# A change to a kernel

A Trainium2 kernel in raw Bass. Each change is traced through the code before it is run; then its result is given, and at the end why.

## The inputs

From the reference program:

~~~python
D_MODEL = 1024
BATCH = 1
SEQ = 256
DEPTH = 2
CTX_LEN = 256
GRID_W = 64
EPS = 1e-6
SSM_WIDTH = 512
SSM_GROUP = 16
SSM_GROUPS = SSM_WIDTH // SSM_GROUP
SSM_STATE = 64
DT_MIN = 0.001
DT_MAX = 0.1
RET_WIDTH = 512
RET_HEADS = 4
RET_HEAD_DIM = RET_WIDTH // RET_HEADS
RET_CHUNK = 128
ROPE_BASE = 10000.0
PEER_HEADS = 8
PEER_NKEYS = 128
PEER_EXPERTS = PEER_NKEYS * PEER_NKEYS
PEER_DKEY = 128
PEER_TOPK = 16
PEER_BLOCK = 128
IN_COLS = SSM_WIDTH + 4 * RET_WIDTH + 2 * D_MODEL
IN_SPLITS = (SSM_WIDTH, SSM_WIDTH + RET_WIDTH, SSM_WIDTH + 2 * RET_WIDTH,
             SSM_WIDTH + 3 * RET_WIDTH, SSM_WIDTH + 4 * RET_WIDTH,
             SSM_WIDTH + 4 * RET_WIDTH + D_MODEL)
kernel_name = "hybrid_s5_retention_peer_diffusion_trunk"
~~~

The reference program's inputs, by name, type and shape:

~~~text
x: float32 [1, 256, 1024]
c: float32 [1, 1024]
ctx: float32 [1, 256, 1024]
c_ctx: float32 [1024]
w_mod: float32 [2, 1024, 6144]
b_mod: float32 [2, 6144]
norm1_g: float32 [2, 1024]
norm2_g: float32 [2, 1024]
w_in: float32 [2, 1024, 4608]
ssm_B_re: float32 [2, 32, 64, 16]
ssm_B_im: float32 [2, 32, 64, 16]
ssm_C_re: float32 [2, 32, 16, 64]
ssm_C_im: float32 [2, 32, 16, 64]
ssm_D: float32 [2, 512]
ssm_lam_re_f: float32 [2, 32, 64]
ssm_lam_im_f: float32 [2, 32, 64]
ssm_log_dt_f: float32 [2, 32]
ssm_lam_re_b: float32 [2, 32, 64]
ssm_lam_im_b: float32 [2, 32, 64]
ssm_log_dt_b: float32 [2, 32]
w_ssm_glu: float32 [2, 512, 2048]
ret_decay_f: float32 [2, 4]
ret_decay_b: float32 [2, 4]
w_ret_up: float32 [2, 512, 1024]
w_out: float32 [2, 1024, 1024]
peer_w_q: float32 [2, 1024, 1024]
peer_sub_keys: float32 [2, 8, 2, 128, 64]
peer_u: float32 [2, 16384, 1024]
peer_v: float32 [2, 16384, 1024]
final_norm_g: float32 [1024]
~~~

## The kernel

This version passes the check below. Parts that the changes do not touch are left out, as marked.

~~~python
import math
from contextlib import ExitStack
import concourse.bass as bass
import numpy as np
from concourse import mybir
P = 128
DM = 1024
KD = DM // P
CTX, SEQ = 256, 256
TL = CTX + SEQ
DEPTH = 2
SSM = 512
NT = 16
CT = SSM // P
RH = 4
GRID_W = 64
EPS = 1e-6
NH, NK, TOPK = 8, 128, 16
# ... lines 19 to 21 left out
RING = 4
SLOT = 2048
# ... lines 24 to 29 stand in the diff
F32R = mybir.dt.float32r
BF16 = mybir.dt.bfloat16
# ... lines 32 to 36 left out
C_ID, C_ONES_D, C_STRIP, C_IOTA, C_PERM, C_I16, C_EPS, C_HPI = 0, 128, 256, 384, 512, 640, 656, 657
# ... lines 38 to 40 left out
C_N = 757
NG, T8 = 32, 8
NC = TL // T8
M_T, M_COS, M_SIN, M_N = 0, NC, NC + SEQ, NC + 2 * SEQ
# ... lines 45 to 50 left out
TWO_PI_IN = 6.283185
S_LR, S_RHO, S_RHI, S_RLO, S_BR, S_BI = range(6)
S_DT, S_TH, S_T0, S_T1, S_T2, S_COS, S_SIN, S_K, S_R = range(6, 15)
LANES = DEPTH * NG
# ... lines 55 to 62 left out
def next_mod(stage):
    return {("route", 0, 1): 0, ("route", 0, 0): 1}.get(stage)
# ... lines 65 to 71 stand in the diff
    return LAST if stage == ("route", 0, 1) else 0
def dense_tokens(l):
# ... lines 74 to 91 left out
BASE = first_units()
# ... lines 93 to 115 left out
def norms_before(st):
    return [s for s in STAGES if s[0] in ("norm1", "norm2", "final")].index(st)
# ... lines 118 to 122 left out
    def link(self, ins):
        self.mark(ins)
        self.eng.wait_ge(self.sem, self.value())
# ... lines 126 to 133 left out
def build_program(nc, a, until=None):
    stages = STAGES if until is None else STAGES[:until]
    ctx = ExitStack()
    with ctx:
        def sb(name, shape, dt=F32, on=ctx):
            return on.enter_context(nc.sbuf_tensor(name, shape, dt))
        def sem(name):
            return ctx.enter_context(nc.semaphore(name))
        lend = ExitStack()
        xT = sb("xT", [P, KD, TL], on=lend)
        lend.close()
        lend = ExitStack()
        hLo0 = sb("hLo0", [P, KD, TL], F32R, on=lend)
        lend.close()
        lend = ExitStack()
# ... lines 149 to 151 left out
        cst = sb("cst", [P, C_N])
        par = sb("par", [P, N_N])
        s5p = sb("s5p", [P, 6, LANES])
# ... lines 155 to 157 left out
        lend = ExitStack()
        ring = sb("ring", [P, RING, SLOT], on=lend)
        lend.close()
        elo = sb("elo", [P, RING, SLOT], F32R)
        mix = ExitStack()
        mcst = sb("mcst", [P, M_N], on=mix)
        cond0 = sb("cond0", [P, KD, 32], on=mix)
        mcol = sb("mcol", [P, 48], on=mix)
        lend = ExitStack()
        hT = sb("hT", [P, KD, TL], on=lend)
        lend.close()
        lend = ExitStack()
        hHi = sb("hHi", [P, KD, TL], F32R, on=lend)
# ... lines 171 to 176 stand in the diff
        vN = sb("vN", [P, TL // P, SSM], on=mix)
        kT = sb("kT", [P, RH, TL], on=mix)
        lend = ExitStack()
        pj = sb("pj", [P, 24, TL], on=lend)
        lend.close()
        lend = ExitStack()
        hiP = sb("hiP", [P, KD, TL], F32R, on=lend)
        loP = sb("loP", [P, KD, TL], F32R, on=lend)
        lend.close()
        lend = ExitStack()
# ... lines 187 to 189 left out
        lend = ExitStack()
# ... lines 191 to 206 left out
        pw = sb("pw", [P, 2, NG, 17], on=sub)
        r8 = sb("r8", [P, NG], on=sub)
        scr = sb("scr", [P, 4, TL], on=sub)
        phase = sb("phase", [P, NG, 17], on=sub)
# ... lines 211 to 222 stand in the diff
        late = ExitStack()
        mrowL = sb("mrowL", [P, 3 * DM], on=late)
        late.close()
# ... lines 226 to 229 left out
        unat = pj[:, 20:24, :].rearrange("p a b -> p (a b)").rearrange("p (g r c) -> p g r c", r=4, c=16)
        ynat = gst[:, 1, :, :].rearrange("p g c -> p (g c)").rearrange("p (t c) -> p t c", t=T8)
        pmag = tab[:, :, :, :].rearrange("p a g c -> p (a g c)")[:, 0:NG * 17].rearrange("p (a b) -> p a b", b=17)
# ... lines 233 to 320 left out
        ps = ctx.enter_context(nc.psum_tensor("ps", [P, 8, 512], F32))
# ... lines 322 to 325 left out
        mcst_in = sem("mcst_in")
        x_held = sem("x_held")
        x_low_back, x_half_back, x_back = sem("x_low_back"), sem("x_half_back"), sem("x_back")
        stored = sem("stored")
        used = [sem(f"used{s}") for s in range(RING)]
        dve_own, act_own = sem("dve_own"), sem("act_own")
        cond_zero, cond_ready, mod_row, mod_col, mod_done = sem("cond_zero"), sem("cond_ready"), sem("mod_row"), sem("mod_col"), sem("mod_done")
        mod_out = sem("mod_out")
        s5_lam, s5_angle, s5_trig = sem("s5_lam"), sem("s5_angle"), sem("s5_trig")
        pow_arg, pow_trig = sem("pow_arg"), sem("pow_trig")
        q_ready, g_ready, w_ps, w_copied = sem("q_ready"), sem("g_ready"), sem("w_ps"), sem("w_copied")
        k_ps, k_copied, kbar_ready, k_out, m_in = (
# ... lines 338 to 341 left out
        sq_ready, mean_ready, std_ready, h_ready = sem("sq_ready"), sem("mean_ready"), sem("std_ready"), sem("h_ready")
        h_scaled = sem("h_scaled")
        proj_out = sem("proj_out")
# ... lines 345 to 365 left out
        lo_ready, fwh_ready, fwl_ready, swh_ready, swl_ready = (
            sem("lo_ready"), sem("fwh_ready"), sem("fwl_ready"), sem("swh_ready"), sem("swl_ready"))
        h_rebuilt, x_again = sem("h_rebuilt"), sem("x_again")
        nat_ready, nat_low = sem("nat_ready"), sem("nat_low")
# ... lines 370 to 376 left out
        hL = pj[:, 0:KD, 0:CTX]
# ... lines 378 to 383 left out
        def arrived(eng, u, i=None, per=0):
            n = 16 * (u // RING + 1)
            eng.wait_ge(unit_in[u % RING], n if i is None else i * (16 * per // RING) + n)
        def unit_used(eng, u, i=None, per=0):
            n = u // RING + 1
            eng.wait_ge(used[u % RING], n if i is None else i * (per // RING) + n)
        def slot(u, k, n):
            return ring[:, u % RING, 0:k * n].rearrange("p (k n) -> p k n", n=n)
        CREDIT = {s.name: n for s, n in ((mod_row, 4), (gate_ready, 4), (gate_ps, 4), (w_ready, 2))}
# ... lines 393 to 401 stand in the diff
            return x.rearrange("p (c r) -> p c r", r=4)
        def front_high_at(k):
            return wA[:, :] if k % 2 else wX[:, 0, :]
# ... lines 405 to 419 left out
        def _(sp):
            sp.dma_start(cst[:, :], a["consts"]).then_inc(const_in, 16)
            sp.dma_start(par[:, :], a["params"]).then_inc(const_in, 16)
            sp.dma_start(xT[:, :, :], a["x_t"]).then_inc(const_in, 16)
            def load(u, src, i=None, per=0):
                n = u // RING
                if i is None:
                    if n >= 1:
                        sp.wait_ge(used[u % RING], n)
                else:
                    sp.wait_ge(used[u % RING], i * (per // RING) + n)
                w = src.shape[-1]
                sp.dma_start(ring[:, u % RING, 0:w], src).then_inc(unit_in[u % RING], 16)
# ... lines 433 to 440 left out
            def load_in(l, k, i=None):
                e, n = BASE[("experts", l, 0)] + k, units_before(("experts", l, 0)) + k - RING
                if i is not None:
                    sp.wait_ge(a_ready, i * RING + (n + 1))
                    src = a["experts"][l, bass.ds(i * RING + k, 1)].rearrange("o p n -> (o p) n")
                else:
# ... lines 447 to 450 left out
                    src = a["experts"][l, k]
                sp.dma_start(ring[:, e % RING, 0:DM], src[:, 0:DM]).then_inc(u_in[e % RING], 16)
            def load_out(l, k, i=None):
                e = BASE[("experts", l, 0)] + k
                sp.wait_ge(used[e % RING], e // RING if i is None else i + e // RING)
                src = a["experts"][l, k] if i is None else a["experts"][l, bass.ds(i * RING + k, 1)].rearrange("o p n -> (o p) n")
                sp.dma_start(ring[:, e % RING, DM:2 * DM], src[:, DM:2 * DM]).then_inc(unit_in[e % RING], 16)
# ... lines 458 to 472 left out
            for st in stages:
                kind, l, h = st
                u = BASE[st]
                if kind == "mod":
# ... lines 477 to 488 stand in the diff
                        sp.wait_ge(kbar_ready, n + 1)
                        scratch = a["k_scratch"][n]
                        sp.dma_start(scratch, kbar[:, :, :]).then_inc(k_out, 16)
                        sp.wait_ge(k_out, 16 * (n + 1))
                        for b in range(T8):
# ... lines 494 to 504 stand in the diff
                        if i + 1 < S5_ITER:
                            load(u + 4 * i + 4, a["s5_bc"][l, i + 1])
                        taps(i)
                        load(u + 4 * i + 3, a["w_side"][l, 3 * i + 2])
# ... lines 509 to 513 left out
                elif kind == "route":
                    stream(u, a["w_q"][l], WQ_UNITS)
                    if h == 1:
                        sp.wait_ge(h_ready, KD * (norms_before(("norm2", l, h)) + 1))
                        sp.dma_start(keys[:, :, :], a["keys"][l]).then_inc(keys_in, 16)
# ... lines 519 to 531 left out
                elif kind == "experts" and l < DEPTH - 1:
                    back = a["gate_scratch"].rearrange("m p n t -> p m n t")
                    load_in(l, RING)
                    for b in range(NEAR // BACK):
# ... lines 536 to 540 left out
                        sp.dma_start(gateA[:, :, s_, :], back[:, :, s_, :]).then_inc(gate_back, 16)
# ... lines 542 to 548 left out
                elif kind == "final":
                    sp.wait_ge(fin_ready, KD)
                    sp.dma_start(a["out"], fout[:, :, :]).then_inc(stored, 16)
                    sp.wait_ge(stored, 16)
        @block.gpsimd
        def _(pool):
            def gather(l, k):
                at = NK - gathers(l) + k
                pool.indirect_dma_start(gbuf[:, k % 2, :], None, a[f"expert_rows{l}"],
                                        bass.IndirectOffsetOnAxis(gidx[:, at:at + 1], 0)).then_inc(gather_in[k % 2], 16)
            for st in stages:
                kind, l, h = st
                if kind == "route":
                    p = passes_before(st)
                    if h:
                        pool.wait_ge(h_ready, KD * (norms_before(("norm2", l, h)) + 1))
                        for k in range(TOPK):
                            last = pool.memset(nth[:, k, :], float(k))
                        last.then_inc(nth_ready, 1)
                    if p + 1 == routes_by(l):
                        pool.wait_ge(h_ready, KD * (norms_before(("norm2", l, h)) + 1))
                        pool.dma_start(a["x_scratch"], xT[:, :, :]).then_inc(x_held, 16)
                elif kind == "gates":
                    gb, first = groups_before(st), NK - gathers(l)
                    idxT = peer_tiles(l)[1]
                    pool.wait_ge(gidx_ready, l + 1)
                    if l == DEPTH - 1:
# ... lines 576 to 581 left out
                    pool.wait_ge(x_held, 16 * (l + 1))
# ... lines 583 to 587 left out
                elif kind == "experts":
# ... lines 589 to 594 left out
                    pool.dma_start(xT[:, lo_, :], a["x_scratch"][:, lo_, :]).then_inc(x_low_back, 16)
                    pool.wait_ge(y_ready, l + 1)
                    pool.dma_start(xT[:, up_, mine], a["x_scratch"][:, up_, mine]).then_inc(x_half_back, 16)
# ... lines 598 to 605 stand in the diff
                    pool.dma_start(xT[:, :, :], a["x_t"]).then_inc(x_again, 16)
        @block.tensor
        def _(pe):
            pe.wait_ge(const_in, 48)
            def mm(out, w, x, start, stop, **k):
                return pe.matmul(out, w, x, start=start, stop=stop, **k)
# ... lines 612 to 617 left out
            def mod_row_of(v, n, bank, cond, i=0):
# ... lines 619 to 625 left out
                last.then_inc(used[v % RING], 1)
# ... lines 627 to 630 left out
            def mod_columns(l, s0, s1, row, bank, begin=0):
                count(pe, mod_row, l * MOD_UNITS + MOD_UNITS // 6 * s1)
                for c in range(s0 * KD, s1 * KD):
# ... lines 634 to 639 stand in the diff
                if kind == "mod":
                    norm_mean(("norm1", 0, 0), hT, TL)
# ... lines 642 to 648 left out
                        norm_mean(st, sq2, 256)
# ... lines 650 to 702 stand in the diff
                            for m in (2 * k, 2 * k + 1):
                                mod_row_of(u + late_at(m), EARLY + m, 4 + m % 4, cond0)
                    if l == 0:
                        mod_columns(0, 2, 5, mrowL, 6, 2)
# ... lines 707 to 713 stand in the diff
                        for g in range(8):
                            for h_ in range(2):
                                rows = unat[:, 8 * i + g, :, :].rearrange("p r c -> p (r c)")
# ... lines 717 to 719 left out
                    def weights(i, c):
# ... lines 721 to 725 left out
                        for g in range(8):
# ... lines 727 to 733 stand in the diff
                            for pos, at, w, kern in ((0, 16, 112, B_BRE), (7, 128, 16, B_RE), (8, 0, 112, B_FRE)):
                                for c in range(2):
                                    for j in range(4):
                                        g = 4 * g2 + j
                                        b_ = ring[:, v % RING, (kern + c) * P + 16 * g:(kern + c) * P + 16 * g + 32]
                                        o = g2 * 256 + 16 * pos
                                        last = mm(ps[32 * j:32 * j + 32, 6, o:o + w], b_, gk[:, c, g, at:at + w],
                                                  c == 0, c == 1)
                        last.then_inc(k_ps, 1)
# ... lines 743 to 775 left out
                    def side(k, i):
# ... lines 777 to 781 left out
                        if l:
                            pe.wait_ge(h_rebuilt, 1)
                        else:
                            pe.wait_ge(swl_ready, 3 * i + k + 1)
                        for j in range(2):
                            for c in range(KD):
# ... lines 788 to 790 left out
                                else:
                                    high, low = side_high_at(3 * i + k), elo[:, v % RING, :]
# ... lines 793 to 796 left out
                        last.then_inc(used[v % RING], 1)
                    def rotated():
                        pe.wait_ge(s_taken, 4 * (l + 1))
                        pe.wait_ge(proj_out, 18 * l + FRONT_UNITS + 2)
                        for j, src in enumerate((qT, kT)):
                            if j:
                                pe.wait_ge(ys_ready, 4 * (l + 1))
                            for hd in range(RH):
                                last = mm(ps[:, 4 + 2 * j + hd // 2, (hd % 2) * 256:(hd % 2) * 256 + 256],
# ... lines 806 to 816 stand in the diff
                        side(0, i)
# ... lines 818 to 890 left out
                elif kind == "merge":
# ... lines 892 to 897 left out
                    def products(j, parts):
                        high, low = weights_of(j)
# ... lines 900 to 1083 left out
        def _(act):
            own = Chain(act, act_own)
# ... lines 1086 to 1097 left out
            def shifted(st, dst, w, lo, row):
                n = norms_before(st)
                for k in range(KD):
                    act.wait_ge(h_scaled, KD * n + k + 1)
                    for hf in range(w // 256):
# ... lines 1103 to 1105 left out
                        src = d if row else by_four_of(scaled(st[1], k, s))
                        last = act.activation(d if row else by_four(hiP[:, k, :], s), src, ACT.Identity,
                                              bias=modT[:, st[1], row, k, side:side + 1])
                    last.then_inc(h_ready, 1)
            def in_order(l):
# ... lines 1111 to 1114 left out
                last.then_inc(nat_ready, 1)
            def front_high(l, k):
                f = BASE[("front", l, 0)] + front_at(l, k)
                arrived(act, f)
                act.activation(front_high_at(k), ring[:, f % RING, :], ACT.Copy).then_inc(fwh_ready, 1)
            def side_high(n):
# ... lines 1121 to 1124 left out
                act.activation(side_high_at(n), ring[:, v % RING, :], ACT.Copy).then_inc(swh_ready, 1)
# ... lines 1126 to 1129 left out
            def mod_rows(u, row, first, n, bank):
                with act.Fori(0, n // RING) as i:
                    for k in range(RING):
                        unit_used(act, u + k, i, RING)
                        act.activation(row[:, bass.ds(i * (256 * RING) + 256 * (first + k), 256)],
                                       ps[:, bank + k, 0:256], ACT.Copy).then_inc(mod_row, 1)
            def merge_high(l, n):
                v = BASE[("merge", l, 0)] + n
                arrived(act, v)
                if n >= 2:
# ... lines 1140 to 1145 stand in the diff
                if kind == "mod":
                    own.link(act.activation(par[:, N_C:N_C + 16], par[:, N_C:N_C + 16], ACT.Silu))
                    filled(cond0, 1)
                    squares(("norm1", 0, 0), hT, 0, TL)
                    own.link(act.activation(lg[:, :], par[:, N_DEC:N_DEC + 16], ACT.Exp))
                    own.link(act.activation(lg[:, :], lg[:, :], ACT.Copy, scale=-1.0))
                    act.activation(sp_(S_DT), par[:, N_LAM + 128:N_LAM + 192], ACT.Exp).then_inc(s5_lam, 1)
# ... lines 1153 to 1155 left out
                    act.activation(sp_(S_COS), sp_(S_T2), ACT.Sin, scale=-1.0,
                                   bias=cst[:, C_HPI:C_HPI + 1]).then_inc(s5_trig, 1)
# ... lines 1158 to 1167 left out
                elif kind == "norm2" or kind == "final":
                    squares(st, sq2 if kind == "norm2" else sq3, CTX * h, 256)
                    stddev(st, rs2, 256)
                    if kind == "norm2":
                        shifted(st, h2T, 256, CTX * h, 3)
# ... lines 1173 to 1209 stand in the diff
                elif kind == "s5":
                    lo, hi = layer_width(l)
                    w_ = hi - lo
                    def tables(i):
# ... lines 1214 to 1218 left out
                        act.activation(cos, cos, ACT.Sin, scale=-TWO_PI_IN,
                                       bias=cst[:, C_HPI:C_HPI + 1])
                        act.activation(tab[:, 1, :, :].rearrange("p g (a b) -> p (g a) b", b=16), phase[:, :, 0:16], ACT.Sin, scale=TWO_PI_IN
                                       ).then_inc(table_ready, 1)
                    def weights_out(i, c):
                        n = 4 * l + i
                        act.wait_ge(w_ps, 2 * n + c + 1)
                        act.activation(wk[:, c, :, :].rearrange("p g x -> p (g x)"),
                                       ps[:, 4:6, :].rearrange("p b x -> p (b x)"), ACT.Copy).then_inc(w_copied, 1)
                    def taps_out(i):
# ... lines 1229 to 1231 left out
                        src = ps[:, 6, :].rearrange("p (g x) -> p g x", g=2)[:, :, 0:240]
                        act.activation(kbar[:, :, :], src, ACT.Copy).then_inc(k_copied, 1)
# ... lines 1234 to 1246 left out
                    def columns_out(i):
                        n = 4 * l + i
                        act.wait_ge(yt_ps, n + 1)
                        act.activation(uT[:, i, :].rearrange("p (c t) -> p c t", t=T8),
                                       ps[:, 7, :].rearrange("p (t c) -> p c t", t=T8), ACT.Copy).then_inc(ys_ready, 1)
                    def side_out(k, i):
                        unit_used(act, u + 4 * i + 1 + k)
                        b = 2 * (k % 2)
                        act.activation(pj[:, 6 * i + 2 * k:6 * i + 2 * k + 2, lo:hi], ps[:, b:b + 2, 0:w_],
                                       ACT.Copy).then_inc(proj_out, 1)
                    def decays():
                        dist = slot(BASE[("ret", l, 0)], 4, 512)
                        act.wait_ge(decay_arg, l + 1)
                        act.activation(decay[:, :, 0, :], decay[:, :, 0, :], ACT.Exp)
                        for hd in range(RH):
                            f, b = 2 * l * RH + hd, (2 * l + 1) * RH + hd
# ... lines 1263 to 1270 stand in the diff
                        side_high(0)
                    taps_out(0)
# ... lines 1273 to 1278 stand in the diff
                        side_out(0, i)
                        if l:
# ... lines 1281 to 1486 left out
        def _(dve):
# ... lines 1488 to 1520 left out
            def front_low(l, k):
                r = (BASE[("front", l, 0)] + front_at(l, k)) % RING
                dve.wait_ge(fwh_ready, FRONT_UNITS * l + k + 1)
                v.tensor_tensor(elo[:, r, :], ring[:, r, :], front_high_at(k).bitcast(F32), ALU.subtract).then_inc(fwl_ready, 1)
# ... lines 1525 to 1532 left out
            for st in stages:
# ... lines 1534 to 1573 left out
                elif kind == "norm1":
# ... lines 1575 to 1591 left out
                    last.then_inc(nat_low, 1)
                elif kind == "norm2":
# ... lines 1594 to 1597 left out
                    dve.wait_ge(h_ready, KD * (norms_before(st) + 1))
# ... lines 1599 to 1604 left out
                elif kind == "front":
# ... lines 1606 to 1612 left out
                    v.tensor_tensor(pmag, kk, wide(S_LR), ALU.mult)
                    link(v.tensor_tensor(phase[:, :, :], kk, wide(S_RHI), ALU.mult))
# ... lines 1615 to 1620 stand in the diff
                    br, bi = (s5p[:, k, lanes].unsqueeze(2).to_broadcast([P, NG, 9]) for k in (S_BR, S_BI))
                    pr, pi = pw[:, 0, :, 8:17], pw[:, 1, :, 8:17]
                    x0, x1, x2, x3 = (scr[:, k, 0:NG * 9].rearrange("p (a b) -> p a b", b=9) for k in range(4))
                    v.tensor_tensor(x0, pr, br, ALU.mult)
                    v.tensor_tensor(x1, pi, bi, ALU.mult)
                    v.tensor_tensor(x2, pr, bi, ALU.mult)
# ... lines 1627 to 1633 stand in the diff
                    w_ = hi - lo
                    dve.wait_ge(mcst_in, 16 * (l + 1))
                    def group(k, i):
                        return s5p[:, k, NG * l + 8 * i:NG * l + 8 * i + 8].unsqueeze(2).to_broadcast([P, 8, NC])
                    def phases(i):
# ... lines 1639 to 1647 left out
                        link(v.tensor_tensor(ph, four(t), four(group(S_RHI, i)), ALU.mult))
                        link(v.tensor_tensor(ph, ph, tn, ALU.subtract))
# ... lines 1650 to 1656 stand in the diff
                                  for k in (B_RE, B_IM))
                        pr, pi = (pw[:, c, 8 * i:8 * i + 8, 0:8].unsqueeze(3).to_broadcast([P, 8, 8, 16]) for c in range(2))
# ... lines 1659 to 1664 left out
                        v.tensor_tensor(q0, q0, x0, ALU.subtract)
# ... lines 1666 to 1672 stand in the diff
                                      for m in (B_CRE, B_CIM))
                            pr, pi = (pw[:, c, 8 * i:8 * i + 8, 8 + at:8 + at + k].unsqueeze(3).to_broadcast([P, 8, k, 16])
# ... lines 1675 to 1689 left out
                    def skip(i):
                        n = 4 * l + i
                        dve.wait_ge(k_copied, n + 1)
                        for g2 in range(2):
# ... lines 1694 to 1700 stand in the diff
                        v.memset(rst[:, :, 0:1], 0.0)
                        v.tensor_copy(rst[:, :, 1:NC], r8[:, 8 * i:8 * i + 8].unsqueeze(2).to_broadcast([P, 8, NC - 1]))
# ... lines 1703 to 1730 left out
                        last.then_inc(hx_ready, 1)
# ... lines 1732 to 1740 stand in the diff
                        if ahead and early:
# ... lines 1742 to 1756 left out
                elif kind == "ret":
# ... lines 1758 to 1781 left out
                    scale = P ** -0.5
# ... lines 1783 to 2097 left out
        at = (t // GRID_W if d < 64 else t % GRID_W).astype(np.float32) * freqs[d % 32]
# ... lines 2099 to 2117 left out
    out["w_side"] = tiles(np.concatenate([q, g, gs, gr], 2), 2).reshape(L, 12, P, 2048)
# ... lines 2119 to 2160 left out
def kernel(**inputs):
# ... lines 2162 to 2165 left out
    aps = {k: nc.dram_tensor(f"in_{k}", a.shape, F32, kind="ExternalInput").ap() for k, a in arrays.items()}
    aps["out"] = nc.dram_tensor("out_t", (P, KD, SEQ), F32, kind="ExternalOutput").ap()
    aps["x_scratch"] = nc.dram_tensor("x_scratch", (P, KD, TL), F32, kind="Internal").ap()
    aps["gate_scratch"] = nc.dram_tensor("gate_scratch", (384 // 8, P, NK - NEAR, 8), F32, kind="Internal").ap()
    aps["k_scratch"] = nc.dram_tensor("k_scratch", (4 * DEPTH, P, 2, 240), F32, kind="Internal").ap()
# ... lines 2171 to 2174 left out
~~~

## The check

Each version is built for the chip and then run in the instruction-level simulator with its race detector on. The run must end, and the outputs must be finite and agree with the reference within bounds. A version can fail by a data race, a semaphore race, a deadlock, NaN or inf, wrong values, a read of memory that it has not written, or a refusal by the build. The simulator fills memory that was never written with NaN and refuses most reads of bytes that still belong to an earlier tile.

## Change 1, to the kernel above

~~~diff
--- before.py
+++ after.py
@@ -24,6 +24,7 @@
 MOD_UNITS = 24
 FRONT_UNITS = 6
 DIST_UNIT = 1
+BC_FIRST = 3
 S5_ITER = 4
 MERGE_UNITS, OUT_UNITS, WQ_UNITS = 8, 4, 4
 F32 = mybir.dt.float32
@@ -65,7 +66,9 @@
 EARLY, LATE = 2 * MOD_UNITS // 6, 3 * MOD_UNITS // 6
 LAST = MOD_UNITS - EARLY - LATE
 def front_at(l, k):
-    return 3 * k if l == 0 else k
+    return 3 * k if l == 0 else k + (k >= BC_FIRST)
+def chunk_unit(l, i):
+    return BASE[("front", 1, 0)] + BC_FIRST if l and i == 0 else BASE[("s5", l, 0)] + 4 * i
 def late_at(m):
     return 3 * (m // 2) + 1 + m % 2
 def last_mod(stage):
@@ -171,6 +174,12 @@
         lend.close()
         ugH = sb("ugH", [P, 2 * CT, TL], F32R, on=mix)
         lend = ExitStack()
+        hs1 = sb("hs1", [P, KD, SEQ], on=lend)
+        lend.close()
+        lend = ExitStack()
+        hLo1 = sb("hLo1", [P, KD, SEQ], F32R, on=lend)
+        lend.close()
+        lend = ExitStack()
         uT = sb("uT", [P, CT, TL], on=lend)
         lend.close()
         uL = sb("uL", [P, CT, TL], F32R, on=mix)
@@ -211,12 +220,6 @@
         tab = sb("tab", [P, 2, 8, NC], on=sub)
         qk = sb("qk", [P, 2, 8, P], on=sub)
         gk = sb("gk", [P, 2, 8, 9 * 16], on=sub)
-        lend = ExitStack()
-        hs1 = sb("hs1", [P, KD, TL], on=lend)
-        lend.close()
-        lend = ExitStack()
-        hLo1 = sb("hLo1", [P, KD, TL], F32R, on=lend)
-        lend.close()
         wk = sb("wk", [P, 2, 8, P], on=sub)
         kbar = sb("kbar", [P, 2, 240], on=sub)
         mk = sb("mk", [P, 8, P], on=sub)
@@ -393,9 +396,9 @@
         def count(eng, s, n):
             eng.wait_ge(s, n + CREDIT[s.name])
         def scaled(l, k, s):
-            return (hs1 if l else xT)[:, k, s]
+            return hs1[:, k, s.start - CTX:s.stop - CTX] if l and s.start >= CTX else xT[:, k, s]
         def low_part(l, k, s):
-            return (hLo1 if l else hLo0)[:, k, s]
+            return hLo1[:, k, s.start - CTX:s.stop - CTX] if l and s.start >= CTX else hLo0[:, k, s]
         def by_four(x, s):
             return x.rearrange("p (r c) -> p c r", c=TL // 4)[:, s.start // 4:s.stop // 4, ::-1]
         def by_four_of(x):
@@ -477,12 +480,17 @@
                     stream(u, a["w_mod"][0, 0:EARLY], EARLY)
                 elif kind == "front":
                     for k in range(FRONT_UNITS):
+                        if l and k == BC_FIRST:
+                            load(chunk_unit(l, 0), a["s5_bc"][l, 0])
+                            sp.wait_ge(h_ready, KD * (norms_before(("norm1", l, 0)) + 1))
+                            sp.dma_start(mcst[:, :], a["mixer_consts"]).then_inc(mcst_in, 16)
                         load(u + front_at(l, k), a["w_front"][l, k])
                         if l == 0:
                             for m in (2 * k, 2 * k + 1):
                                 load(u + late_at(m), a["w_mod"][0, EARLY + m])
-                    sp.wait_ge(h_ready, KD * (norms_before(("norm1", l, 0)) + 1))
-                    sp.dma_start(mcst[:, :], a["mixer_consts"]).then_inc(mcst_in, 16)
+                    if l == 0:
+                        sp.wait_ge(h_ready, KD * (norms_before(("norm1", l, 0)) + 1))
+                        sp.dma_start(mcst[:, :], a["mixer_consts"]).then_inc(mcst_in, 16)
                 elif kind == "s5":
                     def taps(i):
                         n = 4 * l + i
@@ -494,11 +502,18 @@
                             src = scratch.rearrange("(j r) g x -> r g j x", j=4)[0:16, :, :, 16 * b:16 * b + P]
                             dst = mk[16 * b:16 * b + 16, :, :].rearrange("p (g j) x -> p g j x", g=2)
                             sp.dma_start(dst, src).then_inc(m_in, 16)
-                    load(u, a["s5_bc"][l, 0])
-                    for k in range(3):
-                        load(u + 1 + k, a["w_side"][l, k])
-                    load(u + 4, a["s5_bc"][l, 1])
-                    taps(0)
+                    if l:
+                        load(u + 1, a["w_side"][l, 0])
+                        taps(0)
+                        load(u + 2, a["w_side"][l, 1])
+                        load(u + 3, a["w_side"][l, 2])
+                        load(u + 4, a["s5_bc"][l, 1])
+                    else:
+                        load(u, a["s5_bc"][l, 0])
+                        for k in range(3):
+                            load(u + 1 + k, a["w_side"][l, k])
+                        load(u + 4, a["s5_bc"][l, 1])
+                        taps(0)
                     for i in range(1, S5_ITER):
                         load(u + 4 * i + 1, a["w_side"][l, 3 * i])
                         load(u + 4 * i + 2, a["w_side"][l, 3 * i + 1])
@@ -598,8 +613,8 @@
                     pool.dma_start(xT[:, up_, other], a["x_scratch"][:, up_, other]).then_inc(x_back, 16)
                 elif kind == "front" and l:
                     pool.wait_ge(nat_low, l + 1)
-                    pool.wait_ge(proj_out, 18 * l + 2)
-                    pool.tensor_tensor(hL, hHi[:, :, CTX:TL].bitcast(F32), hLo1[:, :, CTX:TL].bitcast(F32),
+                    pool.wait_ge(proj_out, 18 * l + 3)
+                    pool.tensor_tensor(hL, hHi[:, :, CTX:TL].bitcast(F32), hLo1[:, :, :].bitcast(F32),
                                        ALU.add).then_inc(h_rebuilt, 1)
                 elif kind == "ret" and l == 0:
                     pool.wait_ge(proj_out, 18)
@@ -634,6 +649,54 @@
                     at = (c - begin * KD) * P
                     last = mm(ps[:, bank, 2 * c:2 * c + 2], row[:, at:at + P], cst[:, C_SEL:C_SEL + 2], True, True)
                 last.then_inc(mod_col, 1)
+            def front_unit(l, k):
+                f = BASE[("front", l, 0)] + front_at(l, k)
+                arrived(pe, f)
+                if k >= 2:
+                    pe.wait_ge(proj_out, 18 * l + k - 1)
+                b = 2 * (k % 2)
+                high, low = front_high_at(k), elo[:, f % RING, :]
+                pe.wait_ge(fwh_ready, FRONT_UNITS * l + k + 1)
+                if k < 4:
+                    def token_rows(part, t, c):
+                        s = slice(t * P, (t + 1) * P)
+                        if k < 2:
+                            x = (hiP if part < 2 else loP)[:, c, s]
+                        else:
+                            x = hHi[:, c, s] if part < 2 else low_part(l, c, s)
+                        w = (low if part == 1 else high)[:, c * 256:c * 256 + 256]
+                        o = ps[:, (0, 1, 6, 7)[t], 0:256] if k == 0 else ps[:, b + t // 2, (t % 2) * 256:(t % 2) * 256 + 256]
+                        return mm(o, x, w, part + c == 0, part == 2 and c == KD - 1)
+                    if k == 0:
+                        for part in range(3):
+                            if part == 1:
+                                pe.wait_ge(fwl_ready, FRONT_UNITS * l + 1)
+                            for c in range(KD):
+                                if part == 0:
+                                    pe.wait_ge(h_ready, KD * norms_before(("norm1", l, 0)) + c + 1)
+                                if part == 2:
+                                    pe.wait_ge(lo_ready, KD * l + c + 1)
+                                for t in range(TL // P):
+                                    last = token_rows(part, t, c)
+                    else:
+                        pe.wait_ge(fwl_ready, FRONT_UNITS * l + k + 1)
+                        if k == 2:
+                            pe.wait_ge(nat_ready, l + 1)
+                            pe.wait_ge(nat_low, l + 1)
+                        for t in range(TL // P):
+                            for part in range(3):
+                                for c in range(KD):
+                                    last = token_rows(part, t, c)
+                else:
+                    pe.wait_ge(fwl_ready, FRONT_UNITS * l + k + 1)
+                    for j in range(2):
+                        for c in range(KD):
+                            s_ = slice((j * KD + c) * P, (j * KD + c + 1) * P)
+                            mm(ps[:, b + j, :], high[:, s_], hHi[:, c, :], c == 0, False)
+                            mm(ps[:, b + j, :], low[:, s_], hHi[:, c, :], False, False)
+                            for at in (slice(0, CTX), slice(CTX, TL)) if l else (slice(0, TL),):
+                                last = mm(ps[:, b + j, at], high[:, s_], low_part(l, c, at), False, c == KD - 1 and at.stop == TL)
+                last.then_inc(used[f % RING], 1)
             for st in stages:
                 kind, l, h = st
                 u = BASE[st]
@@ -650,53 +713,8 @@
                 elif kind == "final":
                     norm_mean(st, sq3, 256)
                 elif kind == "front":
-                    for k in range(FRONT_UNITS):
-                        f = u + front_at(l, k)
-                        arrived(pe, f)
-                        if k >= 2:
-                            pe.wait_ge(proj_out, 18 * l + k - 1)
-                        b = 2 * (k % 2)
-                        high, low = front_high_at(k), elo[:, f % RING, :]
-                        pe.wait_ge(fwh_ready, FRONT_UNITS * l + k + 1)
-                        if k < 4:
-                            def token_rows(part, t, c):
-                                s = slice(t * P, (t + 1) * P)
-                                if k < 2:
-                                    x = (hiP if part < 2 else loP)[:, c, s]
-                                else:
-                                    x = hHi[:, c, s] if part < 2 else low_part(l, c, s)
-                                w = (low if part == 1 else high)[:, c * 256:c * 256 + 256]
-                                o = ps[:, (0, 1, 6, 7)[t], 0:256] if k == 0 else ps[:, b + t // 2, (t % 2) * 256:(t % 2) * 256 + 256]
-                                return mm(o, x, w, part + c == 0, part == 2 and c == KD - 1)
-                            if k == 0:
-                                for part in range(3):
-                                    if part == 1:
-                                        pe.wait_ge(fwl_ready, FRONT_UNITS * l + 1)
-                                    for c in range(KD):
-                                        if part == 0:
-                                            pe.wait_ge(h_ready, KD * norms_before(("norm1", l, 0)) + c + 1)
-                                        if part == 2:
-                                            pe.wait_ge(lo_ready, KD * l + c + 1)
-                                        for t in range(TL // P):
-                                            last = token_rows(part, t, c)
-                            else:
-                                pe.wait_ge(fwl_ready, FRONT_UNITS * l + k + 1)
-                                if k == 2:
-                                    pe.wait_ge(nat_ready, l + 1)
-                                    pe.wait_ge(nat_low, l + 1)
-                                for t in range(TL // P):
-                                    for part in range(3):
-                                        for c in range(KD):
-                                            last = token_rows(part, t, c)
-                        else:
-                            pe.wait_ge(fwl_ready, FRONT_UNITS * l + k + 1)
-                            for j in range(2):
-                                for c in range(KD):
-                                    s_ = slice((j * KD + c) * P, (j * KD + c + 1) * P)
-                                    mm(ps[:, b + j, :], high[:, s_], hHi[:, c, :], c == 0, False)
-                                    mm(ps[:, b + j, :], low[:, s_], hHi[:, c, :], False, False)
-                                    last = mm(ps[:, b + j, :], high[:, s_], low_part(l, c, slice(0, TL)), False, c == KD - 1)
-                        last.then_inc(used[f % RING], 1)
+                    for k in range(FRONT_UNITS - (l > 0)):
+                        front_unit(l, k)
                         if l == 0:
                             if k == 1:
                                 pe.wait_ge(proj_out, 1)
@@ -707,7 +725,7 @@
                 elif kind == "s5":
                     lo, hi = layer_width(l)
                     w_ = hi - lo
-                    pe.wait_ge(proj_out, 18 * l + FRONT_UNITS)
+                    pe.wait_ge(proj_out, 18 * l + (2 if l else FRONT_UNITS))
                     def chunks(i):
                         n = 4 * l + i
                         pe.wait_ge(ys_ready, max(n - 1, 0))
@@ -727,7 +745,7 @@
                             last = pe.transpose(ps[:, 4 + g // 4, (g % 4) * P:(g % 4) * P + P], qk[:, c, g, :], ident)
                         last.then_inc(w_ps, 1)
                     def taps(i):
-                        n, v = 4 * l + i, u + 4 * i
+                        n, v = 4 * l + i, chunk_unit(l, i)
                         pe.wait_ge(g_ready, n + 1)
                         pe.wait_ge(yn_ready, n)
                         for g2 in range(2):
@@ -806,11 +824,13 @@
                                           cst[:, C_PERM:C_PERM + P], src[:, hd, CTX:TL], True, True)
                             last.then_inc(rope_ps, 1)
                     chunks(0)
-                    arrived(pe, u)
+                    arrived(pe, chunk_unit(l, 0))
                     weights(0, 0)
                     pe.wait_ge(mod_out, 1)
                     taps(0)
                     weights(0, 1)
+                    if l:
+                        front_unit(l, FRONT_UNITS - 1)
                     for i in range(S5_ITER):
                         ahead = i + 1 < S5_ITER
                         drive(i)
@@ -1140,6 +1160,39 @@
                     unit_used(act, v - 2)
                 w = merge_width(n)
                 act.activation(mwH[:, n % 2, 0:w], ring[:, v % RING, 0:w], ACT.Copy).then_inc(mwh_ready, 1)
+            def front_out(l, k):
+                u = BASE[("front", l, 0)]
+                unit_used(act, u + front_at(l, k))
+                b = 2 * (k % 2)
+                if k < 4:
+                    src = ps[:, b:b + 2, :].rearrange("p b (t c) -> p (b t) c", c=256)
+                    if k < 2:
+                        dst = unat[:, 16 * k:16 * k + 16, :, :].rearrange("p g r c -> p r g c")
+                        src = src.rearrange("p r (g c) -> p r g c", c=16)
+                    else:
+                        dst = vN[:, :, (k - 2) * 256:(k - 1) * 256]
+                else:
+                    dst, src = kT[:, 2 * k - 8:2 * k - 6, :], ps[:, b:b + 2, :]
+                if k == 0:
+                    act.activation(dst[:, 0:2, :, :], ps[:, 0:2, 0:256].rearrange("p r (g c) -> p r g c", c=16), ACT.Copy)
+                    act.activation(dst[:, 2:4, :, :], ps[:, 6:8, 0:256].rearrange("p r (g c) -> p r g c", c=16), ACT.Copy
+                                   ).then_inc(proj_out, 1)
+                else:
+                    act.activation(dst, src, ACT.Copy).then_inc(proj_out, 1)
+                if l == 0:
+                    for m in (2 * k, 2 * k + 1):
+                        unit_used(act, u + late_at(m))
+                        act.activation(mrowL[:, 256 * m:256 * m + 256], ps[:, 4 + m % 4, 0:256], ACT.Copy
+                                       ).then_inc(mod_row, 1)
+                if k + 2 < FRONT_UNITS:
+                    front_high(l, k + 2)
+                if k == 0:
+                    act.wait_ge(pow_arg, l + 1)
+                    own.link(act.activation(pw[:, 0, :, :], phase[:, :, :], ACT.Abs))
+                    act.activation(pw[:, 0, :, :], pw[:, 0, :, :], ACT.Sin, scale=-TWO_PI_IN, bias=cst[:, C_HPI:C_HPI + 1])
+                    act.activation(pw[:, 1, :, :], phase[:, :, :], ACT.Sin, scale=TWO_PI_IN)
+                    act.activation(pmag, pmag, ACT.Exp)
+                    act.activation(r8[:, :], s5p[:, S_LR, l * NG:(l + 1) * NG], ACT.Exp, scale=8.0).then_inc(pow_trig, 1)
             for st in stages:
                 kind, l, h = st
                 u = BASE[st]
@@ -1173,37 +1226,8 @@
                 elif kind == "front":
                     front_high(l, 1)
                     in_order(l)
-                    act.wait_ge(pow_arg, l + 1)
-                    own.link(act.activation(pw[:, 0, :, :], phase[:, :, :], ACT.Abs))
-                    act.activation(pw[:, 0, :, :], pw[:, 0, :, :], ACT.Sin, scale=-TWO_PI_IN, bias=cst[:, C_HPI:C_HPI + 1])
-                    act.activation(pw[:, 1, :, :], phase[:, :, :], ACT.Sin, scale=TWO_PI_IN)
-                    act.activation(pmag, pmag, ACT.Exp)
-                    act.activation(r8[:, :], s5p[:, S_LR, l * NG:(l + 1) * NG], ACT.Exp, scale=8.0).then_inc(pow_trig, 1)
-                    for k in range(FRONT_UNITS):
-                        unit_used(act, u + front_at(l, k))
-                        b = 2 * (k % 2)
-                        if k < 4:
-                            src = ps[:, b:b + 2, :].rearrange("p b (t c) -> p (b t) c", c=256)
-                            if k < 2:
-                                dst = unat[:, 16 * k:16 * k + 16, :, :].rearrange("p g r c -> p r g c")
-                                src = src.rearrange("p r (g c) -> p r g c", c=16)
-                            else:
-                                dst = vN[:, :, (k - 2) * 256:(k - 1) * 256]
-                        else:
-                            dst, src = kT[:, 2 * k - 8:2 * k - 6, :], ps[:, b:b + 2, :]
-                        if k == 0:
-                            act.activation(dst[:, 0:2, :, :], ps[:, 0:2, 0:256].rearrange("p r (g c) -> p r g c", c=16), ACT.Copy)
-                            act.activation(dst[:, 2:4, :, :], ps[:, 6:8, 0:256].rearrange("p r (g c) -> p r g c", c=16), ACT.Copy
-                                           ).then_inc(proj_out, 1)
-                        else:
-                            act.activation(dst, src, ACT.Copy).then_inc(proj_out, 1)
-                        if l == 0:
-                            for m in (2 * k, 2 * k + 1):
-                                unit_used(act, u + late_at(m))
-                                act.activation(mrowL[:, 256 * m:256 * m + 256], ps[:, 4 + m % 4, 0:256], ACT.Copy
-                                               ).then_inc(mod_row, 1)
-                        if k + 2 < FRONT_UNITS:
-                            front_high(l, k + 2)
+                    for k in range(FRONT_UNITS - (l > 0)):
+                        front_out(l, k)
                     if l == 0:
                         act.wait_ge(mod_col, 2)
                         act.activation(mcol[:, :], ps[:, 6, 2 * 2 * KD:2 * 5 * KD], ACT.Copy).then_inc(mod_out, 1)
@@ -1263,8 +1287,6 @@
                             act.activation(decay[:, hd, 1, :], dist[:, 2, :], ACT.Exp, scale=lg[:, f:f + 1])
                             last = act.activation(dtmp[:, hd, :], dist[:, 3, :], ACT.Exp, scale=lg[:, b:b + 1])
                         last.then_inc(decay_ready, 1)
-                    if l:
-                        act.wait_ge(h_rebuilt, 1)
                     chunks_out(0)
                     weights_out(0, 0)
                     if not l:
@@ -1273,6 +1295,9 @@
                     weights_out(0, 1)
                     if not l:
                         side_high(1)
+                    else:
+                        front_out(l, FRONT_UNITS - 1)
+                        act.wait_ge(h_rebuilt, 1)
                     tables(0)
                     for i in range(S5_ITER):
                         ahead = i + 1 < S5_ITER
@@ -1615,6 +1640,7 @@
                     link(v.tensor_tensor(phase[:, :, :], phase[:, :, :], turns, ALU.subtract))
                     link(v.tensor_tensor(phase[:, :, :], phase[:, :, :], tmp, ALU.add))
                     v.tensor_scalar(phase[:, :, :], phase[:, :, :], 0.5, -0.5, ALU.min, ALU.max).then_inc(pow_arg, 1)
+                    front_low(l, 2)
                     dve.wait_ge(pow_trig, l + 1)
                     v.tensor_tensor(pw[:, 0, :, :], pw[:, 0, :, :], pmag, ALU.mult)
                     link(v.tensor_tensor(pw[:, 1, :, :], pw[:, 1, :, :], pmag, ALU.mult))
@@ -1627,7 +1653,7 @@
                     link(v.tensor_tensor(x3, pi, br, ALU.mult))
                     v.tensor_tensor(pr, x0, x1, ALU.subtract)
                     link(v.tensor_tensor(pi, x2, x3, ALU.add))
-                    for k in range(2, FRONT_UNITS):
+                    for k in range(3, 4 if l else FRONT_UNITS):
                         front_low(l, k)
                 elif kind == "s5":
                     lo, hi = layer_width(l)
@@ -1650,7 +1676,7 @@
                         link(v.tensor_tensor(ph, ph, four(tmp), ALU.add))
                         v.tensor_scalar(ph, ph, 0.5, -0.5, ALU.min, ALU.max).then_inc(phase_ready, 1)
                     def kernel_in(i):
-                        n, v_ = 4 * l + i, u + 4 * i
+                        n, v_ = 4 * l + i, chunk_unit(l, i)
                         arrived(dve, v_)
                         dve.wait_ge(w_ps, 2 * n)
                         br, bi = (bc_part(v_, k).rearrange("p (g c) -> p g c", c=16).unsqueeze(2).to_broadcast([P, 8, 8, 16])
@@ -1666,7 +1692,7 @@
                         v.tensor_tensor(q1, q1, x1, ALU.add).then_inc(q_ready, 1)
                         dve.wait_ge(q_ready, n + 1)
                     def kernel_out(i):
-                        n, v_ = 4 * l + i, u + 4 * i
+                        n, v_ = 4 * l + i, chunk_unit(l, i)
                         dve.wait_ge(yn_ps, n)
                         for at, k in ((0, 8), (8, 1)):
                             cr, ci = (bc_part(v_, m).rearrange("p (g c) -> p g c", c=16).unsqueeze(2).to_broadcast([P, 8, k, 16])
@@ -1694,7 +1720,7 @@
                             d = par[:, N_D + 2 * n + g2:N_D + 2 * n + g2 + 1]
                             k0 = kbar[:, g2, 112:128]
                             last = v.scalar_tensor_tensor(k0, cst[:, C_DIAG:C_DIAG + 16], d, k0, ALU.mult, ALU.add)
-                            last.then_inc((used[(u + 4 * i) % RING], kbar_ready)[g2], 1)
+                            last.then_inc((used[chunk_unit(l, i) % RING], kbar_ready)[g2], 1)
                     def states(i):
                         n = 4 * l + i
                         rst = scr[:, 2, :].rearrange("p (g c) -> p g c", c=NC)
@@ -1732,9 +1758,13 @@
                         dve.wait_ge(hx_ready, n + 1)
                     phases(0)
                     kernel_in(0)
+                    if l:
+                        front_low(l, 4)
                     kernel_out(0)
                     if not l:
                         side_low(0)
+                    else:
+                        front_low(l, 5)
                     skip(0)
                     for i in range(S5_ITER):
                         ahead, early = i + 1 < S5_ITER, l > 0 and i > 0
~~~

### Trace

**Step 1. Hunks, in order.**
- `BC_FIRST = 3`. `front_at(1,k)` becomes 0,1,2,4,5,6. `chunk_unit` puts layer 1's first `s5_bc` chunk on ring unit front+3.
- `hs1` and `hLo1` shrink to `[P, KD, SEQ]`. They move from the bytes of `wk` onward to the bytes of `uT`.
- `scaled` and `low_part`: layer 1's context half now uses `xT` and `hLo0`; the other half uses the new buffers at offset −CTX.
- SP front: layer 1 loads the chunk and `mcst` before k=3. SP s5: layer 1 gets its own load order, with `taps(0)` after unit u+1.
- Pool: the wait rises to `18 * l + 3`, and the whole of `hLo1` is read.
- PE: `front_unit` is factored out. Layer 1 runs five units, and the sixth after `weights(0, 1)`. The s5 entry waits for 18+2 instead of 18+6.
- ACT: `front_out` is factored out. The power block moves behind k=0's output, k=5's output goes into s5, and the `h_rebuilt` wait moves behind it.
- DVE: `front_low(l, 2)` comes before the `pow_trig` wait. Layer 1's lows 4 and 5 go between the kernel steps. `chunk_unit` is used in `kernel_in`, `kernel_out` and `skip`.

**Step 2. Do the ring numbers still fit?** Call layer 1's front base f. `first_units` is left out, but six front units make the s5 base f+6. Then `front_at(1,5)=6` takes exactly the place of the old chunk (u+0), and f+3 takes the chunk. SP issues f, f+1, f+2, f+3 (chunk), f+4, f+5, f+6, then f+7=u+1 to u+4. Each unit is loaded once and in rising order, so every `unit_in` count keeps its meaning under that base.

**Step 3. Is each unit freed once?** PE frees the front units with `last.then_inc(used[f % RING], 1)`. DVE frees the chunk with `used[chunk_unit(l, i) % RING]` in `skip(0)`, after `k_copied`, so after `taps`. The load of f+7 waits for f+3's release and f+10 for f+6's. PE's release of f+7 cannot come before DVE's release of f+3, because f+7 is not loaded until then. No count can be met by the wrong increment.

**Step 4. Layer 0 and the moved power block: a circular wait?** DVE now does `pow_arg`, `front_low(l, 2)`, then waits for `pow_trig`. `front_low` waits for `fwh_ready` at 6l+3. ACT gives that through `front_high(l, k + 2)` inside `front_out(l,0)`, which stands before its `act.wait_ge(pow_arg, l + 1)`. `front_out(0)` needs PE's unit 0, and in layer 0 also late units 0 and 1; PE takes those from the ring and the k=0 lows. Nothing there waits for DVE's power products, so this resolves in both layers.

**Step 5. Layer 1 through s5: a deadlock?** PE k=3 needs low 3, still in the front stage. PE k=4 needs `fwl_ready` 11, which DVE gives after `phases(0)` and `kernel_in(0)`. Besides waits on DVE's own work, the visible waits there are `mcst_in` 32, `w_ps` 8 and the chunk's arrival. SP issues chunk and `mcst` after k=2; the chunk's load waits for the release of unit f-1, the last of layer 0's experts, and `mcst` for `h_ready`, from norm1. `w_ps` 8 is layer 0's final count. Low 4 therefore comes, then PE k=4, then ACT `front_out(4)`.

PE goes on with `chunks(0)`, `weights(0,0)` (`q_ready` 5) and `taps(0)` (`g_ready` 5, from `kernel_out(0)`). DVE then wants low 5, hence `fwh_ready` 12. ACT gave it in `front_out(3)`, from unit f+6, whose load waits only for PE's k=2. `skip(0)` needs `k_copied` from `taps_out(0)`, ahead of `front_out(5)` in ACT's order. PE's `front_unit(5)` finds both counts and `proj_out` 22. ACT gets unit f+6 released. SP's u+1 waits for `skip(0)`, and `taps(0)` for `kbar_ready`, given by the same function. No cycle appears.

**Step 6. High and low weight buffers.** k=5's high goes to `wA`, after `front_out(3)` saw k=3 finished. Its low goes to `elo` slot (f+6)%4, last used by k=2. Both earlier readers are complete. Whether `wA` shares bytes with an early s5 buffer is in left-out lines.

**Step 7. PSUM with the weaker entry wait.** `proj_out` 20 covers k=0, including banks 6 and 7. `weights` uses 4–5 and `taps` bank 6; `chunks`' bank is left out. k=4 holds banks 0–1 and k=5 banks 2–3. Before k=5 writes 2–3, `18 * l + k - 1` = 22 covers k=3's evacuation. ACT's `weights_out(0,0)` stands behind `front_out(4)`, and the Trainium skill's PSUM page gives ScalarE a strict FIFO. The waits inside `weights` and `drive` and the first waits inside `side` are left out, so their guard against `front_out(5)` cannot be read. ACT's `tables(0)` and `side_out` do stand behind it.

**Step 8. `hLo1` on the bytes of `uT`.** `uT` holds 4·512 = 2048 words per partition, and `hLo1` 8·256 = 2048: exact overlap, no growth. Can `uT` be written while k=5 still reads `hLo1`? The printed writer is `columns_out`, in the loop. ACT passes `front_out(5)` first, whose `unit_used` waits for PE's last k=5 matmul, and then `act.wait_ge(h_rebuilt, 1)`, which waits for Pool's read. That orders both readers. `chunks_out`'s destination is left out. `weights_out` now runs before `h_rebuilt`, but `wk` no longer shares bytes with `hLo1`.

**Step 9. Indices of the split halves.** `token_rows` slices start at 0, 128, 256, 384; the last two become 0:128 and 128:256 of `hLo1`. For k=4,5 the whole-width call is split at CTX, so no slice straddles in layer 1. The first matmul starts over all 512 columns; the two halves add to disjoint columns with start False. `shifted` walks 256-wide halves, so `scaled` gets whole halves. The DVE writer in norm1 is left out.

**Step 10. Context residual lost?** Layer 1 now overwrites `xT`'s context half. The side products take `hL`, which is 256 wide and built from `CTX:TL`. The output is SEQ wide. The `x_scratch` store copies the half as finite bytes. No printed layer-1 step needs it as residual.

**Step 11. Pool.** `hL` is pj[0:8, 0:CTX], over `hiP`. The wait at 21 is past k=0 and k=1, the `hiP` readers on PE, and `in_order` precedes on ACT. `hL`, `hHi[..., CTX:TL]` and `hLo1` all have shape 8×256, in SBUF.

**Step 12. Weighing.** No printed line gives a fault. The riskiest access is the late k=5 read of `hLo1` under `uT`; `unit_used` in `front_out` and the moved `h_rebuilt` wait close it for the printed writer. What remains is in unseen lines: the destination of `chunks_out`, the PSUM guard in `side`, and earlier owners of the `uT` bytes, any of which would show as a data race. The forecast is a pass.

Verdict before the run: it passes the check (chance of passing: 72 in 100).

### Result

The version read memory that it had not written, or went out of bounds.

~~~text
RuntimeError: Attempt to read data for sbuf tensor xT (id: 6) accessed memory that's potentially conflicting with
  - hLo0 (line 142, 
~~~

## Trying a fix

The message, cut after `(line 142,`, refuses a read of `xT` (id 6) whose bytes `hLo0` now owns. Both are `[P, KD, TL]` on successive `lend` stacks, hence the same bytes. In layer 0 `x_again` reloads `xT`. The changed `low_part` sends layer 1's context lows to `hLo0`; nothing printed restores that half of `xT` before Pool's `pool.dma_start(a["x_scratch"], xT[:, :, :])` in layer 1's route, the likely failing read. Previously `hs1` and `hLo1` kept `xT` intact. A repair must store only tokens 256 to 511 there. Layer 0's store already filled the context half of `x_scratch`, so whole-row reloads still read written bytes; the printed `xT` reloads only write it. Narrowing the store keeps the smaller buffers; restoring `xT` first would add a transfer.

~~~diff
--- before.py
+++ after.py
@@ -583,5 +583,5 @@
                     if p + 1 == routes_by(l):
                         pool.wait_ge(h_ready, KD * (norms_before(("norm2", l, h)) + 1))
-                        pool.dma_start(a["x_scratch"], xT[:, :, :]).then_inc(x_held, 16)
+                        pool.dma_start(a["x_scratch"][:, :, CTX * l:TL], xT[:, :, CTX * l:TL]).then_inc(x_held, 16)
                 elif kind == "gates":
                     gb, first = groups_before(st), NK - gathers(l)
~~~

`CTX * l:TL` is 0:512 in layer 0 and 256:512 in layer 1, so the last store no longer touches bytes of `hLo0`. It remains one transfer with one increment of 16, so `x_held` counts and the space total stay. Layer 1's reloads bring back layer 0's context residual, which the 256-wide output should not need. The risk is a left-out read of `xT`'s context half in layer 1, or a hidden race over the bytes of `uT`. Chance of passing: 77 in 100.

The patched version passed the check.

The pass confirms that the full-width store in layer 1 was the refused read. Whatever reloads layer 1 makes were run as well, and the outputs stayed within bounds; nothing was run on a chip. The patch cures the fault and gives up only the store of that half. "A repair must store only tokens 256 to 511" is too strong, since restoring `xT` first would also do, as the same text says. That the lows are written through `low_part` rests on a left-out line.

## Why change 1 failed

The deciding rule is the check's own: it "refuses most reads of bytes that still belong to an earlier tile", whatever values they hold. Before the change, layer 1's scaled and low parts lay on the bytes of `wk` onward and not on those of `xT`, so `xT` kept all its columns for the store. On a chip the full store would copy finite low parts as residual. The output is `SEQ` wide, so likely only the checker objects.

The trace in hindsight. Step 10 reached the place and closed it wrongly. It said "Layer 1 now overwrites `xT`'s context half" and then "The `x_scratch` store copies the half as finite bytes." It asked only whether the values were needed, and assumed that finite, unneeded bytes may be read.

Step 1 had already recorded that layer 1's context half uses `hLo0`. Setting that beside the consecutive `lend.close()` blocks of `xT` and `hLo0`, and beside the full-width `xT[:, :, :]` in the store, points to the refusal before any run. Step 8 made exactly this kind of comparison for `hLo1` and `uT`, but none was made for `hLo0` and `xT`. It also counted only `hLo1` there, although `hs1` lies on the same bytes too.

Step 12 ranked the `hLo1` read as riskiest, and the failing pair was absent from its list. Its "No printed line gives a fault" was false, since the full-width store is printed, and its "any of which would show as a data race" left out the refusal by owner. The `fwl_ready` and `proj_out` counts of steps 5 and 7 recount correctly, and so do the ring numbers of step 2 under its assumed base. The patched version keeps them all and passed.

To carry over. When a change moves data into a buffer that shares bytes with another name, list every later read under the other name, full-width stores included, and for each either find the write that gives those bytes back or narrow the read so that it leaves them out. Under this check, most reads of unneeded but finite bytes still fail when another name owns them.
